# A change to a kernel

A Trainium2 kernel in raw Bass. Each change is traced through the code before it is run; then its result is given, and at the end why.

## The inputs

From the reference program:

~~~python
D_MODEL = 1024
BATCH = 1
SEQ = 256
DEPTH = 1
HEAD_DIM = 64
BLOCK_Q = 128
N_SB_HEADS = 4
DIL_PATTERNS = ((128, 1), (512, 4), (2048, 16))
N_DIL_GROUPS = len(DIL_PATTERNS)
N_DIL_HEADS = 4
N_FOX_HEADS = 4
N_DIFF_HEADS = 4
DIFF_QK_DIM = HEAD_DIM // 2
N_BRANCH = 4
BRANCH_WIDTH = 4 * HEAD_DIM
D_FF = 4 * D_MODEL
RMS_EPS = 1e-6
N_ALIBI = N_DIL_GROUPS * N_DIL_HEADS + N_DIFF_HEADS
SB_W = N_SB_HEADS * HEAD_DIM
DIL_W = N_DIL_GROUPS * N_DIL_HEADS * HEAD_DIM
FOX_W = N_FOX_HEADS * HEAD_DIM
DIFF_QK_W = N_DIFF_HEADS * 2 * DIFF_QK_DIM
DIFF_V_W = N_DIFF_HEADS * HEAD_DIM
GATE_W = N_BRANCH * D_MODEL
SPLIT_SIZES = (SB_W,) * 3 + (DIL_W,) * 3 + (FOX_W,) * 3 + (N_FOX_HEADS,) + (DIFF_QK_W, DIFF_QK_W, DIFF_V_W) + (GATE_W,)
D_IN = sum(SPLIT_SIZES)
SPLIT_OFFSETS = tuple(sum(SPLIT_SIZES[:i + 1]) for i in range(len(SPLIT_SIZES) - 1))
DEPTH_2 = 2
N_A_LAYERS = DEPTH_2 // 2
N_B_LAYERS = DEPTH_2 - N_A_LAYERS
RET_HEADS = 4
RET_CHUNK = 128
NSA_HEADS = 16
def setup_inputs(seed=0):
    out = dict(first_inputs(seed))
    for name, value in second_inputs(seed + 1).items():
        if name != "x":
            out[name + "_2"] = value
    return out
def setup_inputs(seed=0):
    import zlib
    import numpy as np
    out = dict(_drawn_inputs(seed))
    spreads = {}
    factors = {'lambda_q2': 3.128, 'lambda_k2': 2.994}
    for name, (base, spread) in spreads.items():
        noise = np.random.default_rng([zlib.crc32(name.encode()), seed]).standard_normal(out[name].shape)
        drawn = base * np.exp(spread * noise) if base else spread * noise
        out[name] = __import__('jax').numpy.asarray(drawn.astype(out[name].dtype))
    for name, factor in factors.items():
        out[name] = (out[name] * factor).astype(out[name].dtype)
    return out
~~~

## The kernel

This version passes the check below. Parts that the changes do not touch are left out, as marked.

~~~python
from contextlib import ExitStack
import numpy as np
import concourse.bass as bass
from concourse import mybir
F32 = mybir.dt.float32
F32R = mybir.dt.float32r
ALU = mybir.AluOpType
ACT = mybir.ActivationFunctionType
AX_X = mybir.AxisListType.X
P = 128
SEQ = 256
D = 1024
KT = D // P
TT = SEQ // P
HD = 64
CW = 256
CHUNK = KT * CW
SLOTS = 4
AHEAD = 3
EPS = 1e-6
MASKED = -1e30
N_CMP, CMP_LEN, CMP_STRIDE, CMP_HIDDEN = 15, 32, 16, 256
# ... lines 23 to 31 left out
START = {}
N_CHUNKS = 0
for _name, _n in PHASES:
    START[_name] = N_CHUNKS
# ... lines 36 to 39 left out
GROUP = {}
_g = 0
for _name, _n in PHASES:
    GROUP[_name] = _g
    _g += GROUP_COUNT[_name]
NORMS = ["mix", "mlp", "ret", "ffn0", "nsa", "ffn1"]
# ... lines 46 to 68 left out
def build(nc, io):
    with ExitStack() as ctx:
# ... lines 71 to 78 left out
        hh = sb("hh", [P, KT, SEQ], F32R)
        hl = sb("hl", [P, KT, SEQ], F32R)
        ident = sb("ident", [P, P])
        gains = sb("gains", [P, len(NORMS) + 1, KT])
# ... lines 83 to 98 left out
        negmax = sb("negmax", [P, 8, 8])
        rowsum = sb("rowsum", [P, 8, 8])
# ... lines 101 to 115 left out
        (v_b, s_b1, pt_b1, bias_b, ys1, og) = arena_after(
            after_gate, ("v_b", [P, 2, TT, CW], F32), ("s_b1", [P, 6 * CW], F32), ("pt_b1", [P, 3, 512], F32),
            ("bias_b", [P, 2, 4, SEQ], F32), ("ys1", [P, TT, D], F32), ("og", [P, 3, TT, CW], F32))
# ... lines 119 to 130 left out
        (ksw, vsw, nbias, cbias, ys2, relb, hot, stripsb, kct, vct, peb, hidc, pe_in, gate_n, o_n, gate_f) = arena(
            ("ksw", [HD, 2, GROUPS, SEQ], F32), ("vsw", [P, 2, TT, CW], F32), ("nbias", [P, 16, SEQ], F32),
            ("cbias", [P, TT, 16, N_CMP], F32), ("ys2", [P, TT, D], F32), ("relb", [33, 16], F32),
            ("hot", [33, 384], F32), ("stripsb", [16, 384], F32), ("kct", [HD, 60], F32),
            ("vct", [N_CMP, GROUPS, HD], F32), ("peb", [P, 2, 2], F32), ("hidc", [P, 2, 2, 60], F32),
            ("pe_in", [P, 2, 16, 2], F32), ("gate_n", [P, TT, 48], F32), ("o_n", [P, TT, CW], F32),
            ("gate_f", [48, SEQ], F32))
        after_nsa = 47 * 1024
        nq, ns, npt = arena_after(after_nsa, ("nq", [HD, 4, 4, SEQ], F32), ("ns", [P, 2, 6 * CW], F32),
                                  ("npt", [P, 3, 512], F32))
        kvh, kvl, rgh, rgl = arena_after(after_nsa, ("kvh", [P, KT, SEQ], F32R), ("kvl", [P, KT, SEQ], F32R),
# ... lines 142 to 148 left out
        aux = ctx.enter_context(nc.psum_tensor("aux", [P, 6, 512], F32))
# ... lines 150 to 157 left out
        turned, norm_hi, norm_lo = sem("turned"), sem("norm_hi"), sem("norm_lo")
        dve_step = sem("dve_step")
# ... lines 160 to 163 left out
        probs_max, probs_ready = sem("probs_max"), sem("probs_ready")
        probs_turned, pt_ready, pv_done, o_out = sem("probs_turned"), sem("pt_ready"), sem("pv_done"), sem("o_out")
        sb_l, sb_c, sb_e = sem("sb_l"), sem("sb_c"), sem("sb_e")
# ... lines 167 to 182 left out
        nsa_const, strip_mm, strip_out, strip_io, nbias_in = (sem("nsa_const"), sem("strip_mm"), sem("strip_out"),
                                                              sem("strip_io"), sem("nbias_in"))
        wg_ready, cb_out = sem("wg_ready"), sem("cb_out")
        gath, cmp_raw, cmp_turned, cmp_b, cmp_hid, cmp_kv, kct_out = (sem("gath"), sem("cmp_raw"), sem("cmp_turned"), sem("cmp_b"),
                                                                 sem("cmp_hid"), sem("cmp_kv"), sem("kct_out"))
        ng_mm, ng_out = sem("ng_mm"), sem("ng_out")
        n_scores, n_sout, n_max, n_exp, n_turn, n_pt, n_pv, n_o = (sem("n_scores"), sem("n_sout"), sem("n_max"), sem("n_exp"),
# ... lines 190 to 192 left out
        def group_out(engine, g):
            g = g if isinstance(g, At) else At(g)
            wait(engine, acc_out[g.mod(2)], g.div(2) + 1)
        def turned_back(k):
            return aux[:, k // 2, (k % 2) * SEQ:(k % 2 + 1) * SEQ].rearrange("p (t n) -> p t n", t=2)[:, :, ::-1]
# ... lines 198 to 206 stand in the diff
            c = c if isinstance(c, At) else At(c)
            if c.it is None and c.const >= N_CHUNKS:
                return
            s = c.mod(SLOTS)
            wait(act, full[s], (c.div(SLOTS) + 1) * 16)
            wait(act, mm_done, c - (SLOTS - 1))
            nc.scalar.activation(wh[:, s, :], raw[:, s, :], ACT.Copy).then_inc(hi_ready, 1)
        def split_lo(dve, c):
            c = c if isinstance(c, At) else At(c)
            if c.it is None and c.const >= N_CHUNKS:
                return
            s = c.mod(SLOTS)
            wait(dve, hi_ready, c + 1)
            nc.vector.tensor_tensor(wl[:, s, :], raw[:, s, :], wh[:, s, :].bitcast(F32),
                                    ALU.subtract).then_inc(lo_ready, 1)
# ... lines 222 to 228 left out
        def product_t(pe, c, g, ah, al, ready=None):
            c, g = (c if isinstance(c, At) else At(c)), (g if isinstance(g, At) else At(g))
            take(pe, c)
            bank, s = claim(pe, g), c.mod(SLOTS)
            for sub in range(2):
                out = bank[:, sub * SEQ:(sub + 1) * SEQ]
                for k in range(KT):
                    if ready and sub == 0:
                        pe.wait_ge(*ready(k))
                    cols = slice(k * CW + sub * P, k * CW + (sub + 1) * P)
                    mm(out, wh[:, s, cols], ah[:, k, :], start=(k == 0))
                    mm(out, wh[:, s, cols], al[:, k, :])
                    last = mm(out, wl[:, s, cols], ah[:, k, :], stop=(k == KT - 1))
            last.then_inc(mm_done, 1)
# ... lines 243 to 263 left out
        def norm_act_squares(act, n, x_waits):
            for t in range(TT):
                for s, v in x_waits(t):
                    act.wait_ge(s, v)
                nc.scalar.activation(xn[:, t, :], x[:, t, :], ACT.Square,
                                     accum_out=sums[:, t:t + 1]).then_inc(squares, 1)
# ... lines 270 to 278 left out
        def norm_dve_diagonals(dve, n):
            for t in range(TT):
                dve.wait_ge(rstd_ready, TT * n + t + 1)
                nc.vector.tensor_scalar(scale_d[:, t, :], ident[:], rstd[:, t:t + 1], None,
                                        ALU.mult).then_inc(diag_ready, 1)
        def norm_pe(pe, m):
            for t in range(TT):
                pe.wait_ge(diag_ready, TT * m + t + 1)
                for k in range(KT):
                    c0 = (k % 2) * SEQ + t * P
                    tr = mm(aux[:, k // 2, c0:c0 + P], x[:, t, k * P:(k + 1) * P], scale_d[:, t, :], start=True, stop=True)
                    if t == TT - 1 and k % 2:
                        tr.then_inc(turned, 1)
        def norm_act_hi(act, n, count, slot, dst):
            for k in range(KT):
                if k % 2 == 0:
                    act.wait_ge(turned, 4 * n + k // 2 + 1)
                nc.scalar.activation(dst[:, k, :], aux[:, k // 2, (k % 2) * SEQ:(k % 2 + 1) * SEQ], ACT.Copy,
                                     scale=gains[:, slot, k:k + 1]).then_inc(norm_hi, 1)
        def norm_dve_lo(dve, count, slot, dst, hi):
            for k in range(KT):
                if k % 2 == 0:
                    dve.wait_ge(norm_hi, KT * count + k + 2)
                nc.vector.scalar_tensor_tensor(dst[:, k, :], aux[:, k // 2, (k % 2) * SEQ:(k % 2 + 1) * SEQ],
                                               gains[:, slot, k:k + 1], hi[:, k, :].bitcast(F32),
                                               ALU.mult, ALU.subtract).then_inc(norm_lo, 1)
        def normed(before):
            return lambda k: (norm_lo, before + k + 1)
# ... lines 307 to 310 left out
        def _(sp):
# ... lines 312 to 314 left out
            sp.dma_start(gains[:], io["gains"]).then_inc(const_in, 16)
# ... lines 316 to 333 left out
        def _(pool):
            g = nc.gpsimd
            def load(dst, src, s):
                pool.dma_start(dst, src).then_inc(s, 16)
# ... lines 338 to 349 left out
            g.tensor_scalar(small[:, 0, :], small[:, 1, :], 1.0 / HD, EPS, ALU.mult, ALU.add).then_inc(rstd_step, 1)
# ... lines 351 to 360 left out
            def hid_lo_step(dst_l, full_value, dst_h, n):
                wait(pool, hid_hi, n + 1)
                g.tensor_tensor(dst_l, full_value, dst_h.bitcast(F32), ALU.subtract).then_inc(hid_lo, 1)
# ... lines 364 to 376 left out
            for h in range(RET_HEADS):
                for i in range(2):
                    n = 2 * h + i
                    group_out(pool, GROUP["ret"] + 6 * h + i)
                    dst = (rq, rk)[i]
# ... lines 382 to 384 left out
                    g.tensor_tensor(dst[:, 1, :], ra[:, 1, 0, :], ra[:, 0, 1, :], ALU.add).then_inc(rot_out, 1)
# ... lines 386 to 409 left out
            pool.wait_ge(mm_done, START["kv"])
# ... lines 411 to 418 left out
            pool.wait_ge(ng_mm, 1)
# ... lines 420 to 424 left out
            pool.wait_ge(nbias_in, 16)
            for t, n in ((0, first_late), (1, N_CMP)):
                key = CMP_LEN - 1 + P * (1 - t)
                ins = g.tensor_copy(cbias[:, t, :, 0:n], nbias[:, :, key:key + CMP_STRIDE * (n - 1) + 1:CMP_STRIDE])
            ins.then_inc(cb_out, 1)
# ... lines 430 to 435 left out
            ffn_pool(1)
            post(3)
        @block.scalar
# ... lines 439 to 448 stand in the diff
                act.wait_ge(f_in, 1)
                a.activation(fz[:, 1], fz[:, 0], ACT.Abs).then_inc(f_e, 1)
                act.wait_ge(f_e, 1)
                a.activation(fz[:, 1], fz[:, 1], ACT.Exp, scale=-1.0).then_inc(f_e, 1)
                act.wait_ge(f_e, 2)
                a.activation(fz[:, 1], fz[:, 1], ACT.Ln, bias=1.0).then_inc(f_e, 1)
            def q_out(p):
# ... lines 456 to 459 left out
                if p < 5:
                    for half in range(2):
                        ins = a.activation(
# ... lines 463 to 465 left out
                    ins.then_inc(acc_out[g % 2], 1)
                else:
                    act.wait_ge(scores_done, 5)
                    for head in range(4):
                        for comp in range(2):
                            ins = a.activation(q_b[0:32, (p + comp) % 2, head, :],
                                               bank[32 * head:32 * head + 32, comp * SEQ:(comp + 1) * SEQ],
                                               ACT.Copy, scale=32 ** -0.5)
                    ins.then_inc(acc_out[g % 2], 1)
            def v_out(p):
# ... lines 476 to 478 left out
                a.activation(v_b[:, p % 2].rearrange("p t n -> p (t n)"), acc[g % 2][:],
                             ACT.Copy).then_inc(acc_out[g % 2], 1)
            def exps(b):
                if b == 0:
                    t = pt_b1[:].rearrange("p a n -> p (a n)")
                    act.wait_ge(scores_out, 1)
                    a.activation(t, s_b1[:], ACT.Abs).then_inc(sb_l, 1)
                    act.wait_ge(sb_l, 1)
# ... lines 487 to 494 stand in the diff
                    for h in range(4):
                        w = P * (t + 1)
                        lo = h * P if t == 0 else 512 + h * SEQ
                        ins = a.activation(s_b1[:, lo:lo + w], s_b1[:, lo:lo + w], ACT.Exp,
                                           bias=negmax[:, b, 4 * t + h:4 * t + h + 1],
                                           accum_out=rowsum[:, b, 4 * t + h:4 * t + h + 1])
                ins.then_inc(probs_ready, 1)
            def pt_out(b):
                for j in range(3):
                    act.wait_ge(probs_turned, 3 * b + j + 1)
                    a.activation(pt_b1[:, j, :], aux[:, (3, 4, 0)[j], :], ACT.Copy).then_inc(pt_ready, 1)
            for p in range(6):
# ... lines 507 to 518 stand in the diff
                    a.activation(small[:, 2:5, :], small[:, 2:5, :], ACT.Exp).then_inc(act_step, 1)
            def gate_out(c):
                n = c - START["gates"]
                g = n + GROUP["gates"]
# ... lines 523 to 526 left out
            split_hi(act, c + 3)
            gate_out(At(c))
            pt_out(5)
# ... lines 530 to 542 left out
            for k in range(KT):
                if k % 2 == 0:
                    act.wait_ge(ys_turned, k // 2 + 1)
                a.activation(ysh1[:, k, :], aux[:, k // 2, (k % 2) * SEQ:(k % 2 + 1) * SEQ], ACT.Copy).then_inc(ys_hi, 1)
            for i in range(4):
                split_hi(act, START["branch"] + i + 3)
            for j in range(4):
                act.wait_ge(mix_ready, j + 1)
                a.activation(hh[:, 2 * j:2 * j + 2, :], gate[:, 2 * j:2 * j + 2, :], ACT.Copy).then_inc(norm_hi, 1)
            for i in range(4):
                split_hi(act, START["out"] + i + 3)
            def norm(n, extra, slot, dst, x_waits):
                norm_act_squares(act, n, x_waits)
                hi_part(n, slot, dst)
            def hi_part(n, slot, dst):
                m = n if n < 3 else n - 1
                for k in range(KT):
                    if k % 2 == 0:
                        act.wait_ge(turned, 4 * m + k // 2 + 1)
                    a.activation(dst[:, k, :], aux[:, k // 2, (k % 2) * SEQ:(k % 2 + 1) * SEQ], ACT.Copy,
                                 scale=gains[:, slot, k:k + 1]).then_inc(norm_hi, 1)
# ... lines 564 to 567 left out
            with act.Fori(0, 4) as it:
                for s in range(4):
# ... lines 570 to 577 left out
                    a.activation(hid1h[:, bass.ds((n * 2).value, 2), :], r1[:, s % 2, 1], ACT.Copy).then_inc(hid_hi, 1)
# ... lines 579 to 582 left out
            for h in range(RET_HEADS):
                c0, g0 = START["ret"] + 6 * h, GROUP["ret"] + 6 * h
                for i in range(6):
                    split_hi(act, c0 + i + 3)
                    g = g0 + i
                    if i in (2, 3):
                        act.wait_ge(mm_done, c0 + i + 1)
                        wait(act, ro_done, 2 * h)
                        a.activation(rv[:, :, (i - 2) * CW:(i - 1) * CW],
                                     acc[g % 2][:].rearrange("p (t n) -> p t n", t=2), ACT.Copy).then_inc(acc_out[g % 2], 1)
# ... lines 593 to 597 left out
                    if i == 4:
                        for t in range(TT):
                            act.wait_ge(ro_done, 2 * h + t + 1)
                            wait(act, ry_turned, 2 * h)
                            a.activation(ry[:, t, :], aux[:, 3 + t, :], ACT.Square,
                                         accum_out=small[:, 4, t:t + 1]).then_inc(ro_sq, 1)
                for kk in range(4):
                    if kk % 2 == 0:
                        act.wait_ge(ry_turned, 2 * h + kk // 2 + 1)
                    a.activation(yth[:, 4 * h + kk, :], aux[:, 1 + kk // 2, (kk % 2) * SEQ:(kk % 2 + 1) * SEQ],
                                 ACT.Copy).then_inc(yt_hi, 1)
            def post(n, name, per, junk):
                c0, g0 = START[name], GROUP[name]
                for cb in range(4):
# ... lines 612 to 616 left out
                    for t in range(TT):
                        a.activation(junk[:, t, 0:CW], acc[g % 2][:, t * CW:(t + 1) * CW], ACT.Square, scale=D ** -0.5,
                                     accum_out=psums[:, t, cb:cb + 1]
                                     ).then_inc(post_sq, 1)
            def ffn_act(layer):
                name = f"ffn_in_{layer}"
                n0 = 16 + FFN_KT * layer
                def one(c, g, n, s, tile, first):
# ... lines 625 to 627 left out
                    group_out(act, g)
                    a.activation(hid2h[:, tile, :], ft[:, s % 2:s % 2 + 1, :], ACT.Copy).then_inc(hid_hi, 1)
# ... lines 630 to 633 left out
                for s in range(20, 22):
                    one(At(START[name] + s), At(GROUP[name] + s), At(n0 + s), s, slice(s, s + 1), False)
            post(0, "ret_out", 2, ry)
            norm(4, 0, 3, hh, lambda t: [(post_done, t + 1)])
# ... lines 638 to 649 stand in the diff
                    act.wait_ge(ng_mm, 1)
                    a.activation(gate_f[:].rearrange("p (t n) -> p t n", t=2),
                                 aux[0:48, 0, 0:SEQ].rearrange("p (t n) -> p t n", t=2)[:, :, ::-1],
# ... lines 653 to 660 stand in the diff
                        a.activation(hidc[:, i, sub, :], aux[:, 2 + i, 64 * sub:64 * sub + 60], ACT.Silu,
                                     bias=peb[:, i, sub:sub + 1]).then_inc(cmp_hid, 1)
                g = GROUP["nsa_q"] + i
                act.wait_ge(mm_done, START["nsa_q"] + i + 1)
                bank = acc[g % 2]
                for half in range(2):
                    ins = a.activation(nq[:, i].rearrange("p (s h) (t n) -> p s h t n", h=2, t=2)[:, :, half],
                                       backwards(bank[HD * half:HD * half + HD, :]
# ... lines 669 to 697 stand in the diff
                a.activation(ysh2[:, k, :].rearrange("p (t n) -> p t n", t=2), turned_back(k), ACT.Copy).then_inc(nys_hi, 1)
            post(2, "nsa_out", 1, o_n)
            norm(6, 0, 5, hh, lambda t: [(post_done, 2 * TT + t + 1)])
            ffn_act(1)
            post(3, "ffn_out_1", 3, ft)
        @block.vector
        def _(dve):
            v = nc.vector
            steps = [0]
            def chain(ins):
                steps[0] += 1
                ins.then_inc(dve_step, 1)
# ... lines 710 to 718 stand in the diff
            v.tensor_copy(wfh[:], w_f[:]).then_inc(wf_ready, 1)
            dve.wait_ge(wf_ready, 1)
            v.tensor_tensor(wfl[:], w_f[:], wfh[:].bitcast(F32), ALU.subtract).then_inc(wf_ready, 1)
            def forget_z():
                dve.wait_ge(f_done, 1)
                v.tensor_scalar(fz[:, 0], aux[0:4, 4, 0:SEQ], b_f[:, 0:1], -1.0, ALU.add, ALU.mult).then_inc(f_in, 1)
            def forget_sums():
                dve.wait_ge(f_e, 3)
                chain(v.scalar_tensor_tensor(fz[:, 0], fz[:, 0], 0.0, fz[:, 1], ALU.max, ALU.add))
                chain(v.tensor_tensor_scan(cum[:, 1], fz[:, 0], fz[:, 0], 0.0, ALU.add, ALU.max))
                v.tensor_scalar(cum[:, 0], cum[:, 1], -1.0, None, ALU.mult).then_inc(cum_out, 1)
# ... lines 730 to 732 left out
            def k_out(p):
# ... lines 734 to 737 left out
                if p < 5:
                    for half in range(2):
                        ins = v.tensor_copy(k_b[:, p % 2].rearrange("p (s h) n -> p s h n", h=2)[:, :, half, :],
                                            bank[HD * half:HD * half + HD, :].rearrange("p (s n) -> p s n", s=2))
                    ins.then_inc(acc_out[g % 2], 1)
                else:
                    dve.wait_ge(scores_done, 5)
                    for head in range(4):
                        for comp in range(2):
                            ins = v.tensor_copy(k_b[0:32, (p + comp) % 2, head, :],
                                                bank[32 * head:32 * head + 32, comp * SEQ:(comp + 1) * SEQ])
                    ins.then_inc(acc_out[g % 2], 1)
            def heads(ap):
                return ap.rearrange("p (h n) -> p h n", h=4)
            def softmax_in(b):
# ... lines 753 to 755 left out
                bias = bias_b[:, b % 2]
                chain(v.tensor_tensor(heads(s_b1[:, 0:512]), heads(aux[:, 0, :]), bias[:, :, P:SEQ], ALU.add))
                ins = v.tensor_tensor(s_b1[:, 512:1536].rearrange("p (h n) -> p h n", h=4),
                                      aux[:, 1:3, :].rearrange("p a (h n) -> p (a h) n", h=2), bias, ALU.add)
                ins.then_inc(scores_out, 1)
                dve.wait_ge(scores_out, b + 1)
                if b == 0:
# ... lines 763 to 765 left out
                    for tt in range(TT):
                        for h in range(4):
                            w = P * (tt + 1)
                            lo = h * P if tt == 0 else 512 + h * SEQ
                            seg = t[:, lo:lo + w][:, ::-1]
                            ins = v.tensor_tensor_scan(seg, seg, seg, 0.0, ALU.add, ALU.max)
                    chain(ins)
                    v.tensor_tensor(s_b1[:], s_b1[:], t, ALU.subtract).then_inc(sb_e, 1)
                    return
                v.tensor_reduce(negmax[:, b, 0:4], heads(s_b1[:, 0:512]), AX_X, ALU.max, negate=True).then_inc(probs_max, 1)
                v.tensor_reduce(negmax[:, b, 4:8], heads(s_b1[:, 512:1536]), AX_X, ALU.max, negate=True).then_inc(probs_max, 1)
# ... lines 777 to 784 left out
            def attn_out(b):
# ... lines 786 to 790 left out
                elif b == 4:
                    chain(v.reciprocal(coef[:, 4, :], rowsum[:, 4, :]))
                    v.tensor_tensor(cols(ys1, 2), o_bank(), per_row(coef[:, 4, :]), ALU.mult).then_inc(o_out, 1)
                elif b == 5:
                    chain(v.reciprocal(coef[:, 5, :], rowsum[:, 5, :]))
                    v.tensor_tensor(og_of(0), o_bank(), per_row(coef[:, 5, :]), ALU.mult).then_inc(o_out, 1)
                else:
                    chain(v.reciprocal(coef[:, 6, :], rowsum[:, 6, :]))
                    chain(v.tensor_scalar(coef[:, 7, :], coef[:, 6, :], lam[:, 5:6], None, ALU.mult))
                    v.tensor_tensor(og_of(1), o_bank(), per_row(coef[:, 7, :]), ALU.mult).then_inc(o_out, 1)
            def dilated():
# ... lines 802 to 805 left out
                for i in range(3):
                    ins = v.tensor_tensor(small[:, 2 + i, :], m, negmax[:, 1 + i, :], ALU.subtract)
                ins.then_inc(sb_c, 1)
                dve.wait_ge(act_step, 2)
                for i in range(3):
                    ins = v.tensor_tensor(small[:, 5 + i, :], small[:, 2 + i, :], rowsum[:, 1 + i, :], ALU.mult)
# ... lines 812 to 815 left out
                for i in range(3):
                    ins = v.tensor_tensor(coef[:, i, :], small[:, 2 + i, :], small[:, 6, :], ALU.mult)
                chain(ins)
                for i in range(3):
                    ins = v.tensor_tensor(og_of(i), og_of(i), per_row(coef[:, i, :]), ALU.mult)
# ... lines 821 to 823 left out
            def differential():
# ... lines 825 to 832 left out
                v.tensor_tensor(cols(ys1, 3), og_of(1), per_row(small[:, 3, :]), ALU.mult).then_inc(ys_ready, 1)
# ... lines 834 to 864 left out
            for n in range(4):
                split_lo(dve, START["branch"] + n + 3)
                for j in range(4):
# ... lines 868 to 877 left out
                    if n == 3:
# ... lines 879 to 882 left out
                        dve.wait_ge(norm_hi, KT + j + 1)
                        v.tensor_tensor(hl[:, 2 * j:2 * j + 2, :], aa, hh[:, 2 * j:2 * j + 2, :].bitcast(F32),
                                        ALU.subtract).then_inc(norm_lo, 1)
            def add_to_x(name, per):
                c0, g0 = START[name], GROUP[name]
# ... lines 888 to 895 left out
            def lo_part(slot, dst, hi, before):
                for k in range(KT):
                    if k % 2 == 0:
                        dve.wait_ge(norm_hi, before + k + 2)
                    v.scalar_tensor_tensor(dst[:, k, :], aux[:, k // 2, (k % 2) * SEQ:(k % 2 + 1) * SEQ],
                                           gains[:, slot, k:k + 1], hi[:, k, :].bitcast(F32),
                                           ALU.mult, ALU.subtract).then_inc(norm_lo, 1)
# ... lines 903 to 905 left out
            with dve.Fori(0, 4) as it:
                for s in range(4):
# ... lines 908 to 914 left out
                    v.tensor_tensor(r1[:, s % 2, 1], rr, rr, ALU.mult).then_inc(sq_ready, 1)
# ... lines 916 to 918 left out
            for t in range(TT):
                v.scalar_tensor_tensor(x[:, t, :], x[:, t, :], rstd[:, t:t + 1], grow1[:], ALU.mult,
                                       ALU.mult).then_inc(first_done, 1)
# ... lines 922 to 924 left out
            for h in range(RET_HEADS):
                c0, g0 = START["ret"] + 6 * h, GROUP["ret"] + 6 * h
                for i in range(6):
# ... lines 928 to 936 left out
                    if i == 2:
# ... lines 938 to 940 left out
                        v.tensor_tensor(rst[:, SEQ:384], aux[:, 0, SEQ:384], decay[:, h, 0:P], ALU.mult).then_inc(st_out, 1)
                for t in range(TT):
# ... lines 943 to 947 left out
                    v.scalar_tensor_tensor(ry[:, t, :], aux[:, 3 + t, :], small[:, 5, t:t + 1], rg[:, t, :],
                                           ALU.mult, ALU.mult).then_inc(ro_y, 1)
                for kk in range(4):
                    if kk % 2 == 0:
                        dve.wait_ge(yt_hi, 4 * h + kk + 2)
                    v.tensor_tensor(ytl[:, 4 * h + kk, :], aux[:, 1 + kk // 2, (kk % 2) * SEQ:(kk % 2 + 1) * SEQ],
                                    yth[:, 4 * h + kk, :].bitcast(F32), ALU.subtract).then_inc(yt_lo, 1)
            def post(n, name, per, mixed, grow):
                c0, g0 = START[name], GROUP[name]
# ... lines 957 to 991 left out
            post(0, "ret_out", 2, mixed0, grow0)
            norm_dve_diagonals(dve, 4)
            lo_part(3, hl, hh, 28)
# ... lines 995 to 1007 stand in the diff
                dve.wait_ge(mm_done, kv + i + 1)
                if i:
                    dve.wait_ge(gath, 4 * i)
                bank = acc[g % 2]
                for half in range(2):
                    for sh in range(2):
                        ins = v.tensor_copy(
                            t2[HD * sh:HD * sh + HD].rearrange("p (s h) n -> p s h n", h=2)[:, :, half, 0:SEQ - sh],
                            bank[HD * half:HD * half + HD, :].rearrange("p (s n) -> p s n", s=2)[:, :, sh:SEQ])
                ins.then_inc(acc_out[g % 2], 1)
# ... lines 1018 to 1029 left out
                v.tensor_tensor(rgl[:, i, :, 60:62], pe_in[:, i], rgh[:, i, :, 60:62].bitcast(F32), ALU.subtract).then_inc(gath, 1)
            def plain_k(i, dst):
                g = g0 + i
                dve.wait_ge(mm_done, kv + i + 1)
                for half in range(2):
                    ins = v.tensor_copy(dst.rearrange("p (s h) n -> p s h n", h=2)[:, :, half, :],
                                        acc[g % 2][HD * half:HD * half + HD, :].rearrange("p (s n) -> p s n", s=2))
                ins.then_inc(acc_out[g % 2], 1)
            def plain_v(i, dst):
                g = g0 + i
                dve.wait_ge(mm_done, kv + i + 1)
                v.tensor_copy(dst.rearrange("p t n -> p (t n)"), acc[g % 2][:]).then_inc(acc_out[g % 2], 1)
            def cmp_bias(j):
                dve.wait_ge(cmp_turned, j + 1)
                v.tensor_copy(peb[:, j, 0:2], aux[:, 2 + j, 60:125:64]).then_inc(cmp_b, 1)
# ... lines 1045 to 1050 left out
            v.tensor_tensor(wgl[:], w_gate[:], wgh[:].bitcast(F32), ALU.subtract).then_inc(wg_ready, 1)
# ... lines 1052 to 1055 left out
            split_lo(dve, kv + 5)
# ... lines 1057 to 1059 left out
            split_lo(dve, kv + 6)
            plain_v(3, vsw[:, 0])
            split_lo(dve, kv + 7)
            plain_k(4, ksw[:, 1])
            split_lo(dve, kv + 8)
            plain_v(5, vsw[:, 1])
            for j in range(2):
# ... lines 1067 to 1086 stand in the diff
                    chain(v.tensor_tensor(heads(nsb[:, 0:512]), heads(aux[:, 0, :]), bias[:, :, P:SEQ], ALU.add))
                    v.tensor_tensor(nsb[:, 512:1536].rearrange("p (h n) -> p h n", h=4),
                                    aux[:, 1:3, :].rearrange("p a (h n) -> p (a h) n", h=2), bias, ALU.add
                                    ).then_inc(n_sout, 1)
                    dve.wait_ge(n_sout, b + 1)
# ... lines 1092 to 1098 stand in the diff
                                    cbias[:, :, 4 * g:4 * g + 4, :], ALU.add).then_inc(n_sout, 1)
                    dve.wait_ge(n_sout, b + 1)
# ... lines 1101 to 1106 stand in the diff
                cc = coef[:, b % 2, :]
                which = (1, 2, 0)[kind]
                chain(v.tensor_scalar(small[:, 0, :], rowsum[:, b % 4, :], 1.1754944e-38, None, ALU.max))
                chain(v.reciprocal(small[:, 1, :], small[:, 0, :]))
                gg = gate_n[:, :, 12 * g:12 * g + 12].rearrange("p t (h b) -> p t h b", b=3)[:, :, :, which]
                chain(v.tensor_tensor(cc.rearrange("p (t h) -> p t h", t=2),
                                      small[:, 1, :].rearrange("p (t h) -> p t h", t=2), gg, ALU.mult))
                dst = cols(ys2, g)
                if kind == 0:
                    v.tensor_tensor(dst, o_bank(), per_row(cc), ALU.mult).then_inc(n_o, 1)
                else:
                    tmp = o_n[:].rearrange("p t (h d) -> p t h d", h=4)
                    v.tensor_tensor(tmp, o_bank(), per_row(cc), ALU.mult).then_inc(n_o, 1)
                    dve.wait_ge(n_o, b + 1)
                    ins = v.tensor_tensor(dst, dst, tmp, ALU.add)
                    if b == 11:
# ... lines 1123 to 1129 stand in the diff
                    n_softmax(b + 2)
                n_out(b)
            for k in range(KT):
                if k % 2 == 0:
                    dve.wait_ge(nys_hi, k + 2)
                v.tensor_tensor(ysl2[:, k, :].rearrange("p (t n) -> p t n", t=2), turned_back(k),
                                ysh2[:, k, :].bitcast(F32).rearrange("p (t n) -> p t n", t=2), ALU.subtract).then_inc(nys_lo, 1)
            post(2, "nsa_out", 1, mixed1, growb)
            norm_dve_diagonals(dve, 6)
            lo_part(5, hl, hh, 52)
# ... lines 1140 to 1142 left out
        def _(pe):
# ... lines 1144 to 1183 left out
            def turn(b):
                turn_probs(s_b1, probs_ready, b + 1, probs_turned)
            def pv(b):
# ... lines 1187 to 1189 left out
                for h in range(4):
                    vh = lambda kt: v_b[:, p % 2, kt, h * HD:(h + 1) * HD]
                    if h == 0:
                        pe.wait_ge(pt_ready, 3 * b + 3)
                    mm(aux[:, 5, h * HD:(h + 1) * HD], pt_b1[:, 0, h * P:(h + 1) * P], vh(0), start=True, stop=True)
                    out = aux[:, 5, 256 + h * HD:256 + (h + 1) * HD]
                    mm(out, pt_b1[:, 1, h * P:(h + 1) * P], vh(0), start=True)
                    last = mm(out, pt_b1[:, 2, h * P:(h + 1) * P], vh(1), stop=True)
                last.then_inc(pv_done, 1)
            for p in range(6):
                product_t(pe, 3 * p, GROUP["qkv"] + 3 * p, hh, hl, None if p else normed(0))
                if p == 0:
# ... lines 1202 to 1210 stand in the diff
            c, g = START["gates"], GROUP["gates"]
            product_t(pe, c, g, hh, hl)
            turn(5)
            product_t(pe, c + 1, g + 1, hh, hl)
            pv(5)
            scores(6)
            product_t(pe, c + 2, g + 2, hh, hl)
            turn(6)
            product_t(pe, c + 3, g + 3, hh, hl)
# ... lines 1220 to 1267 left out
            for h in range(RET_HEADS):
                c0, g0 = START["ret"] + 6 * h, GROUP["ret"] + 6 * h
# ... lines 1270 to 1301 left out
            def ffn_pe(layer, before):
                i0, g0 = START[f"ffn_in_{layer}"], GROUP[f"ffn_in_{layer}"]
                with pe.Fori(0, 5) as it:
                    for s in range(4):
                        product_t(pe, At(i0 + s, 4, it), At(g0 + s, 4, it), hh, hl, None if s else normed(before))
                for s in range(20, 22):
                    product_t(pe, i0 + s, g0 + s, hh, hl)
                o0, g0 = START[f"ffn_out_{layer}"], GROUP[f"ffn_out_{layer}"]
                for cb in range(4):
                    for i in range(3):
                        product_n(pe, o0 + 3 * cb + i, g0 + cb, hid2h, hid2l, KT * i, min(KT, FFN_KT - KT * i), FFN_KT,
                                  None if cb else lambda k: (hid_lo, 2 + 16 + FFN_KT * layer + k + 1))
            norm_pe(pe, 3)
# ... lines 1315 to 1321 stand in the diff
            few_rows(wgh, wgl, 48, 0).then_inc(ng_mm, 1)
            mm(aux[0:16, 4, 0:384], relb[:], hot[:], start=True, stop=True).then_inc(strip_mm, 1)
            product_t(pe, kv + 1, g0 + 1, kvh, kvl)
            product_t(pe, kv + 2, g0 + 2, kvh, kvl)
            product_n(pe, kv + 3, g0 + 3, kvh, kvl)
            product_t(pe, kv + 4, g0 + 4, kvh, kvl)
            product_n(pe, kv + 5, g0 + 5, kvh, kvl)
# ... lines 1329 to 1355 left out
            for sub in range(2):
                mm(aux[0:HD, 4, 0:60], w2k[:, sub, :], hidc[:, 0, sub, :], start=(sub == 0), stop=(sub == 1))
            for g in range(GROUPS):
                for sub in range(2):
                    last = mm(aux[0:N_CMP, 5, g * HD:(g + 1) * HD], hidc[:, 1, sub, g * N_CMP:(g + 1) * N_CMP],
                              w2v[:, sub, :], start=(sub == 0), stop=(sub == 1))
            last.then_inc(cmp_kv, 1)
            product_t(pe, START["nsa_q"] + 2, GROUP["nsa_q"] + 2, hh, hl)
            pe.wait_ge(kct_out, 1)
# ... lines 1365 to 1373 stand in the diff
                for h in range(4):
                    for t in range(TT):
                        toks = slice(t * P, (t + 1) * P)
                        if kind == 2:
                            out, rhs = aux[:, 0, (t * 4 + h) * N_CMP:(t * 4 + h + 1) * N_CMP], kct[:, g * N_CMP:(g + 1) * N_CMP]
# ... lines 1379 to 1381 left out
                            rhs = ksw[:, kind, g, 0:P * (t + 1)]
                        last = mm(out, nq[:, g, h, toks], rhs, start=True, stop=True)
                last.then_inc(n_scores, 1)
# ... lines 1385 to 1393 stand in the diff
                            lo = h * P if j == 0 else 512 + h * SEQ + (j - 1) * P
                            tr = nc.tensor.transpose(n_turn_bank(j)[:, h * P:(h + 1) * P], s[:, lo:lo + P], ident[:])
                    tr.then_inc(n_turn, 1)
            def n_pv_of(b):
# ... lines 1398 to 1400 left out
                for h in range(4):
                    o0, o1 = aux[:, 5, h * HD:(h + 1) * HD], aux[:, 5, 256 + h * HD:256 + (h + 1) * HD]
                    if kind == 2:
                        mm(o0, npt[0:N_CMP, 0, h * P:(h + 1) * P], vct[:, g, :], start=True, stop=True)
                        last = mm(o1, npt[0:N_CMP, 1, h * P:(h + 1) * P], vct[:, g, :], start=True, stop=True)
                    else:
                        vv = lambda kt: vsw[:, kind, kt, g * HD:(g + 1) * HD]
                        mm(o0, npt[:, 0, h * P:(h + 1) * P], vv(0), start=True, stop=True)
# ... lines 1409 to 1416 stand in the diff
                    n_scores_of(b + 2)
                n_pv_of(b)
            turn_ys(ys2, nys_turned, nys_ready)
# ... lines 1420 to 1431 left out
def shape_constants():
# ... lines 1433 to 1438 left out
    bias = [tiles(dist > 0, zero)]
# ... lines 1440 to 1467 left out
def lay_out(a):
# ... lines 1469 to 1498 left out
    kv = a["kv_w_2"]
# ... lines 1500 to 1543 left out
~~~

## The check

Each version is built for the chip and then run in the instruction-level simulator with its race detector on. The run must end, and the outputs must be finite and agree with the reference within bounds. A version can fail by a data race, a semaphore race, a deadlock, NaN or inf, wrong values, a read of memory that it has not written, or a refusal by the build. The simulator fills memory that was never written with NaN and refuses most reads of bytes that still belong to an earlier tile.

## Change 1, to the kernel above

~~~diff
--- before.py
+++ after.py
@@ -198,9 +198,9 @@
         def n_turn_bank(j):
             return acc[0][:, :] if j == 2 else aux[:, 3 + j, :]
         def n_turns_before(b):
-            return 3 * min(b, 8) + 2 * max(b - 8, 0)
+            return 8 * (b // 3) + 3 * (b % 3)
         def n_batch(b):
-            return (b // 2, b % 2) if b < 8 else (b - 8, 2)
+            return b // 3, b % 3
         def backwards(ap):
             return ap[:, :, :, ::-1]
         def split_hi(act, c):
@@ -439,10 +439,11 @@
         def _(act):
             a = nc.scalar
             norm_act_squares(act, 0, lambda t: [(x_in[t], 16)])
-            for c in range(AHEAD):
-                split_hi(act, c)
+            split_hi(act, 0)
             act.wait_ge(const_in, 16 * 2)
             norm_act_hi(act, 0, 0, 0, hh)
+            for c in range(1, AHEAD):
+                split_hi(act, c)
             def forget_act():
                 act.wait_ge(dve_step, 2)
                 a.activation(lam[:, 2:4], lam[:, 0:2], ACT.Exp).then_inc(act_step, 1)
@@ -487,8 +488,6 @@
                     a.activation(t, t, ACT.Exp, scale=-1.0).then_inc(sb_l, 1)
                     act.wait_ge(sb_l, 2)
                     a.activation(t, t, ACT.Ln, bias=1.0).then_inc(sb_l, 1)
-                    act.wait_ge(sb_e, 1)
-                    a.activation(s_b1[:], s_b1[:], ACT.Exp).then_inc(probs_ready, 1)
                     return
                 act.wait_ge(probs_max, 2 * b)
                 for t in range(TT):
@@ -507,12 +506,17 @@
                 split_hi(act, 3 * p + 3)
                 q_out(p)
                 split_hi(act, 3 * p + 4)
-                if p:
+                if p == 0:
+                    forget_act()
+                if p == 1:
+                    act.wait_ge(sb_e, 1)
+                    a.activation(s_b1[:], s_b1[:], ACT.Exp).then_inc(probs_ready, 1)
+                if p > 1:
                     pt_out(p - 1)
-                else:
-                    forget_act()
                 split_hi(act, 3 * p + 5)
                 v_out(p)
+                if p == 1:
+                    pt_out(0)
                 exps(p)
                 if p == 4:
                     act.wait_ge(sb_c, 1)
@@ -638,12 +642,14 @@
             ffn_act(0)
             post(1, "ffn_out_0", 3, ft)
             norm_act_squares(act, 5, lambda t: [(post_done, TT + t + 1)])
-            for k in range(0, KT, 2):
-                act.wait_ge(turned, 4 * 4 + k // 2 + 1)
-                for slot, dst in ((6, kvh), (4, hh)):
-                    for kk in (k, k + 1):
-                        a.activation(dst[:, kk, :], aux[:, kk // 2, (kk % 2) * SEQ:(kk % 2 + 1) * SEQ], ACT.Copy,
-                                     scale=gains[:, slot, kk:kk + 1]).then_inc(norm_hi, 1)
+            for slot, dst in ((6, kvh), (4, hh)):
+                for k in range(KT):
+                    if k % 2 == 0:
+                        act.wait_ge(turned, 4 * 4 + k // 2 + 1)
+                        if slot == 4:
+                            act.wait_ge(norm_lo, 36 + k + 2)
+                    a.activation(dst[:, k, :], aux[:, k // 2, (k % 2) * SEQ:(k % 2 + 1) * SEQ], ACT.Copy,
+                                 scale=gains[:, slot, k:k + 1]).then_inc(norm_hi, 1)
             for i in range(6):
                 split_hi(act, START["kv"] + i + 3)
                 if i == 1:
@@ -653,8 +659,23 @@
                                  ACT.Sigmoid).then_inc(ng_out, 1)
             for i in range(4):
                 split_hi(act, START["cmp"] + i + 3)
+            def n_exps(b):
+                act.wait_ge(n_max, b + 1)
+                for t in range(TT):
+                    for h in range(4):
+                        if b % 3 == 2:
+                            lo, w = (t * 4 + h) * N_CMP, N_CMP
+                        else:
+                            w = P * (t + 1)
+                            lo = h * P if t == 0 else 512 + h * SEQ
+                        ins = a.activation(ns[:, b % 2, lo:lo + w], ns[:, b % 2, lo:lo + w], ACT.Exp,
+                                           bias=negmax[:, b % 4, 4 * t + h:4 * t + h + 1],
+                                           accum_out=rowsum[:, b % 4, 4 * t + h:4 * t + h + 1])
+                ins.then_inc(n_exp, 1)
             for i in range(4):
                 split_hi(act, START["nsa_q"] + i + 3)
+                if i == 3:
+                    n_exps(0)
                 if i < 2:
                     act.wait_ge(cmp_b, i + 1)
                     for sub in range(2):
@@ -669,29 +690,15 @@
                                                  .rearrange("p (s t n) -> p s t n", s=2, t=2)),
                                        ACT.Copy, scale=HD ** -0.5)
                 ins.then_inc(acc_out[g % 2], 1)
-            def n_exps(b):
-                act.wait_ge(n_max, b + 1)
-                for t in range(TT):
-                    for h in range(4):
-                        if b >= 8:
-                            lo, w = (t * 4 + h) * N_CMP, N_CMP
-                        else:
-                            w = P * (t + 1)
-                            lo = h * P if t == 0 else 512 + h * SEQ
-                        ins = a.activation(ns[:, b % 2, lo:lo + w], ns[:, b % 2, lo:lo + w], ACT.Exp,
-                                           bias=negmax[:, b % 4, 4 * t + h:4 * t + h + 1],
-                                           accum_out=rowsum[:, b % 4, 4 * t + h:4 * t + h + 1])
-                ins.then_inc(n_exp, 1)
-            n_exps(0)
             for b in range(12):
-                if b + 1 < 12:
-                    n_exps(b + 1)
-                for j in range(3 if b < 8 else 2):
+                for j in range(3 if b % 3 < 2 else 2):
                     act.wait_ge(n_turn, n_turns_before(b) + j + 1)
-                    if b >= 8:
+                    if b % 3 == 2:
                         a.activation(npt[0:N_CMP, j, :], aux[0:N_CMP, 3 + j, :], ACT.Copy).then_inc(n_pt, 1)
                     else:
                         a.activation(npt[:, j, :], n_turn_bank(j), ACT.Copy).then_inc(n_pt, 1)
+                if b + 1 < 12:
+                    n_exps(b + 1)
             for k in range(KT):
                 if k % 2 == 0:
                     act.wait_ge(nys_turned, k // 2 + 1)
@@ -710,9 +717,10 @@
                 dve.wait_ge(dve_step, steps[0])
             dve.wait_ge(const_in, 16 * 2)
             norm_dve_diagonals(dve, 0)
-            for c in range(AHEAD):
+            split_lo(dve, 0)
+            norm_dve_lo(dve, 0, 0, hl, hh)
+            for c in range(1, AHEAD):
                 split_lo(dve, c)
-            norm_dve_lo(dve, 0, 0, hl, hh)
             dve.wait_ge(table_in, 16 * 7)
             chain(v.tensor_tensor(lamp[:], lams[:, 0:4:2, :], lams[:, 1:4:2, :], ALU.mult))
             chain(v.tensor_reduce(lam[:, 0:2], lamp[:], AX_X, ALU.add))
@@ -995,13 +1003,8 @@
             ffn_dve(0)
             post(1, "ffn_out_0", 3, mixed2, grow2)
             norm_dve_diagonals(dve, 5)
-            for k in range(0, KT, 2):
-                dve.wait_ge(norm_hi, 36 + 2 * k + 4)
-                for slot, dst, hi in ((6, kvl, kvh), (4, hl, hh)):
-                    for kk in (k, k + 1):
-                        v.scalar_tensor_tensor(dst[:, kk, :], aux[:, kk // 2, (kk % 2) * SEQ:(kk % 2 + 1) * SEQ],
-                                               gains[:, slot, kk:kk + 1], hi[:, kk, :].bitcast(F32),
-                                               ALU.mult, ALU.subtract).then_inc(norm_lo, 1)
+            lo_part(6, kvl, kvh, 36)
+            lo_part(4, hl, hh, 36 + KT)
             kv, g0 = START["kv"], GROUP["kv"]
             def t2_take(i):
                 g = g0 + i
@@ -1067,20 +1070,11 @@
                 split_lo(dve, START["cmp"] + 2 * j + 3)
                 split_lo(dve, START["cmp"] + 2 * j + 4)
                 cmp_out(j)
-            for i in range(4):
-                split_lo(dve, START["nsa_q"] + i + 3)
-                if i < 2:
-                    cmp_bias(i)
-                if i == 2:
-                    dve.wait_ge(cmp_kv, 1)
-                    v.tensor_copy(kct[:], aux[0:HD, 4, 0:60])
-                    v.tensor_copy(vct[:], aux[0:N_CMP, 5, 0:256].rearrange("p (g d) -> p g d", g=4)).then_inc(kct_out, 1)
-            dve.wait_ge(ng_mm, 2)
-            chain(v.tensor_copy(gate_n[:].rearrange("p t n -> p (t n)"), aux[:, 4, 0:96]))
-            dve.wait_ge(nbias_in, 16)
             def n_softmax(b):
                 g, kind = n_batch(b)
                 dve.wait_ge(n_scores, b + 1)
+                if b == 0:
+                    dve.wait_ge(nbias_in, 16)
                 nm, nsb = negmax[:, b % 4, :], ns[:, b % 2]
                 if kind < 2:
                     bias = nbias[:, 4 * g:4 * g + 4, :]
@@ -1092,7 +1086,7 @@
                     v.tensor_reduce(nm[:, 0:4], heads(nsb[:, 0:512]), AX_X, ALU.max, negate=True)
                     v.tensor_reduce(nm[:, 4:8], heads(nsb[:, 512:1536]), AX_X, ALU.max, negate=True).then_inc(n_max, 1)
                 else:
-                    if b == 8:
+                    if b == 2:
                         dve.wait_ge(cb_out, 1)
                     s = nsb[:, 0:120].rearrange("p (t h n) -> p t h n", t=2, h=4)
                     v.tensor_tensor(s, aux[:, 0, 0:120].rearrange("p (t h n) -> p t h n", t=2, h=4),
@@ -1101,6 +1095,18 @@
                     chain(v.tensor_reduce(nm, nsb[:, 0:120].rearrange("p (t n) -> p t n", n=N_CMP), AX_X, ALU.max,
                                           negate=True))
                     v.tensor_scalar(nm, nm, 1e20, None, ALU.min).then_inc(n_max, 1)
+            for i in range(4):
+                if i == 3:
+                    dve.wait_ge(ng_mm, 2)
+                    chain(v.tensor_copy(gate_n[:].rearrange("p t n -> p (t n)"), aux[:, 4, 0:96]))
+                    n_softmax(0)
+                split_lo(dve, START["nsa_q"] + i + 3)
+                if i < 2:
+                    cmp_bias(i)
+                if i == 2:
+                    dve.wait_ge(cmp_kv, 1)
+                    v.tensor_copy(kct[:], aux[0:HD, 4, 0:60])
+                    v.tensor_copy(vct[:], aux[0:N_CMP, 5, 0:256].rearrange("p (g d) -> p g d", g=4)).then_inc(kct_out, 1)
             def n_out(b):
                 g, kind = n_batch(b)
                 dve.wait_ge(n_pv, b + 1)
@@ -1123,7 +1129,6 @@
                         ins.then_inc(nys_ready, 1)
                     else:
                         chain(ins)
-            n_softmax(0)
             n_softmax(1)
             for b in range(12):
                 if b + 2 < 12:
@@ -1202,9 +1207,11 @@
                     pe.wait_ge(wf_ready, 2)
                     few_rows(wfh, wfl, 4, 4).then_inc(f_done, 1)
                 product_t(pe, 3 * p + 1, GROUP["qkv"] + 3 * p + 1, hh, hl)
-                if p:
+                if p > 1:
                     turn(p - 1)
                 product_n(pe, 3 * p + 2, GROUP["qkv"] + 3 * p + 2, hh, hl)
+                if p == 1:
+                    turn(0)
                 if p:
                     pv(p - 1)
                 scores(p)
@@ -1315,7 +1322,7 @@
             ffn_pe(0, 28)
             norm_pe(pe, 4)
             kv, g0 = START["kv"], GROUP["kv"]
-            product_t(pe, kv, g0, kvh, kvl, lambda k: (norm_lo, 36 + 4 * (k // 2) + k % 2 + 1))
+            product_t(pe, kv, g0, kvh, kvl, normed(36))
             pe.wait_ge(nsa_const, 16 * 5)
             pe.wait_ge(wg_ready, 2)
             pe.wait_ge(norm_lo, 36 + 2 * KT)
@@ -1365,9 +1372,6 @@
             for t in range(TT):
                 tr = nc.tensor.transpose(aux[:, 4, t * 48:(t + 1) * 48], gate_f[:, t * P:(t + 1) * P], ident[0:48, 0:48])
             tr.then_inc(ng_mm, 1)
-            product_t(pe, START["nsa_q"] + 3, GROUP["nsa_q"] + 3, hh, hl)
-            for i in range(4):
-                group_out(pe, GROUP["nsa_q"] + i)
             def n_scores_of(b):
                 g, kind = n_batch(b)
                 wait(pe, n_sout, b)
@@ -1385,9 +1389,9 @@
             def n_turn_of(b):
                 pe.wait_ge(n_exp, b + 1)
                 s = ns[:, b % 2]
-                for j in range(3 if b < 8 else 2):
+                for j in range(3 if b % 3 < 2 else 2):
                     for h in range(4):
-                        if b >= 8:
+                        if b % 3 == 2:
                             lo = (j * 4 + h) * N_CMP
                             tr = nc.tensor.transpose(aux[0:N_CMP, 3 + j, h * P:(h + 1) * P], s[:, lo:lo + N_CMP], ident[:])
                         else:
@@ -1409,8 +1413,12 @@
                         mm(o1, npt[:, 1, h * P:(h + 1) * P], vv(0), start=True)
                         last = mm(o1, npt[:, 2, h * P:(h + 1) * P], vv(1), stop=True)
                 last.then_inc(n_pv, 1)
+            for i in range(3):
+                group_out(pe, GROUP["nsa_q"] + i)
             n_scores_of(0)
+            product_t(pe, START["nsa_q"] + 3, GROUP["nsa_q"] + 3, hh, hl)
             n_scores_of(1)
+            group_out(pe, GROUP["nsa_q"] + 3)
             for b in range(12):
                 n_turn_of(b)
                 if b + 2 < 12:
~~~

### Trace

1. The diff in order.
 - `n_turns_before`, `n_batch`: NSA batch order becomes group-major (g = b//3, kind = b%3).
 - ACT start: `split_hi(0)`, then `norm_act_hi`, then chunks 1, 2.
 - `exps(0)`: the last Exp on `s_b1` leaves.
 - ACT loop: that Exp goes to p=1 after `split_hi(7)`; `pt_out(0)` goes after `v_out(1)`.
 - ACT norm 5: all of slot 6 (`kvh`), then slot 4 (`hh`) behind `norm_lo`.
 - `n_exps` moves up; `n_exps(0)` is issued at i=3; `n_exps(b+1)` follows the `npt` copies.
 - DVE start: the matching reorder.
 - DVE: two `lo_part` calls replace the paired loop.
 - DVE: `n_softmax(0)` and `gate_n` go to i=3; the `nbias_in` and `cb_out` waits move.
 - PE: `turn(0)` after product 5; `normed(36)`; `n_scores_of(0)` before product nsa_q+3; `b >= 8` tests become `b % 3`.

2. Turn counts. `8 * (b // 3) + 3 * (b % 3)`: b=0 gives 0, b=1 gives 3, b=2 gives 6, b=3 gives 8, b=11 gives 30, and 12 gives 32. Increments are 3, 3, 2 per group, so the prefix sums are 3, 6, 8, which agree. The printed loops in `n_turn_of` and on ACT use 3 or 2 by the same test. The head of `n_pv_of` is left out; whether it holds its own count cannot be seen.

3. Accumulation into `ys2`. Kind 0 writes `dst`; kinds 1 and 2 add. Group 0 now runs b=0, 1, 2, so the write is first. Is the b=0 write ordered before the b=1 add on DVE? It carries `n_o`, and the add sits behind `dve.wait_ge(n_o, b + 1)` = 2, which needs both increments. The b=1 add is chained before b=2. b=11 is (3, 2), so `if b == 11` is still in the add branch and is the last add.

4. Startup. PE product 0 needs `lo_ready` for chunk 0 and `norm_lo` 1..8. ACT gives hi 0, then `norm_hi` 1..8; DVE gives lo 0, then `norm_lo`. Chunks 1 and 2 follow on both engines in the same order. `split_hi(1)` and `split_hi(2)` wait only on DMA and a non-positive `mm_done`. No cycle. PE reads chunk 1 only after `take`, so the delay costs nothing in correctness.

5. Layer-one Exp. Could p=1 work before it need `probs_ready` 1? ACT runs `split_hi(6)` (mm_done 3), `q_out(1)` (product 3), `split_hi(7)` (mm_done 4). PE now issues products 3, 4 and 5 before `turn(0)`, so none of these waits on the Exp. `sb_e` needs DVE's `softmax_in(0)`, which needs `sb_l` 3 from `exps(0)`, issued earlier on ACT.

6. Then `split_hi(8)` needs mm_done 5, `v_out(1)` needs product 5, and product 5 needs lo of chunk 5 and the bank of group 3, emptied by `q_out(1)`. `pt_out(0)` then waits `probs_turned` 1..3 from `turn(0)`, and `pv(0)` waits `pt_ready` 3. The DVE loop body is left out; even with `attn_out(0)` blocking early in its p=1 trip, products up to 5 need only lo 3, 4, 5. Chunk 8's DMA reuses slot 0 after chunk 4, also split by then.

7. Memory in that region. `pt_b1` is scratch for batch 0 until `v.tensor_tensor(s_b1[:], s_b1[:], t, ...)` increments `sb_e`; `pt_out(0)` comes after ACT's wait on `sb_e`. `softmax_in(1)` rewrites `s_b1` after `scores(1)`, which PE issues after `turn(0)`; the Trainium skill's TensorE page says matmuls complete in program order. Bank 0 holds turn j=2; `scores(1)` rewrites it only after `pv(0)` saw `pt_ready` 3. `v_b` slot 0 is rewritten by `v_out(2)`, after product 8, past `pv(0)`. `exps(1)` waits `probs_max` 2, and batch 0 returns before any `probs_max`. `pt_out(p - 1)` for p>1 matches `turn(p - 1)`; each batch is turned once.

8. Norm 5, PSUM. The hazard is ACT and DVE reading one aux bank together: the Trainium skill's PSUM page counts read against read on one bank and quadrant as a collision. Slot 6: ACT reads bank 0 (k=0,1), reaching `norm_hi` 38; DVE waits `before + k + 2` = 38. Slot 4, k=0: ACT waits `norm_lo` 38, both DVE reads of bank 0. k=6: 44, both reads of bank 3. DVE's second pass waits 44+k+2, so 46 at k=0 and 52 at k=6. Every bank handoff is closed in both directions.

9. The counts: the removed loop also started at 36, and the next caller uses 52 = 36+16. PE's `normed(36)` waits 36+k+1, the order in which `kvl[:, k]` now completes. PE still waits `norm_lo` 52 before `few_rows` writes bank 0 and reads `hh`. `norm_lo` rises only on DVE in this stretch, so ACT's new wait is not ambiguous. ACT's wait at 38 depends on slot-6 work already issued: no cycle.

10. Early `n_scores_of(0)`. It reads `nq[:, 0]` and `ksw`; PE waits `group_out` for nsa_q 0..2 and `kct_out`. Banks 0, 1, 2: bank 0's gate logits are read before `gate_f` is transposed; bank 2's readers are `cmp_bias(0)` and ACT's Silu, whose `hidc` feeds the `cmp_kv` matmuls earlier on PE. The exact PE waits there are left out, but those consumers are unchanged.

11. Does the interleave lock? DVE at i=3 waits `ng_mm` 2 (transposes precede scores 0), then `n_scores` 1, `nbias_in`. ACT at i=3 issues `split_hi(nsa_q+6)` (mm_done nsa_q+3, products 0..2), then `n_exps(0)` on `n_max` 1. PE meanwhile runs product nsa_q+3, whose lo came at DVE i=0 and whose bank came from ACT i=1. ACT then drains it. DVE's `split_lo(nsa_q+6)` finds its hi issued before `n_exps(0)`. All advance.

12. Space overlay. `ns` lies 16 KiB into `after_nsa`, past `nq`, where `kvh` and `kvl` also fill 16 KiB, so `ns` covers `rgh`/`rgl`. Is DVE's earlier write to `ns` still late enough? It follows `n_scores` 1, which follows every cmp product on PE. `rowsum` and `negmax` slots 0 have no reader then.

13. Steady loop. PE: turn(b), scores(b+2), pv(b). ACT: pt(b), exps(b+1). DVE: softmax(b+2), out(b). For b=0: exps(0) precedes, turn(0), pt(0); softmax(1) needs scores(1), issued before turn(0); exps(1) needs softmax(1); turn(1) needs exps(1). Nothing points back. `ns[b % 2]` is rewritten by softmax(b+2) after scores(b+2), behind turn(b). Scores(b+2) waits `n_sout` b+2, so banks 0..2 are read out; kind 2 increments `n_sout` once too. `rowsum[(b+1) % 4]` is rewritten after `n_out(b-3)`, since softmax(b+1) follows it on DVE.

14. `acc[0]` for j=2: first written by turn(0), after `group_out(pe, GROUP["nsa_q"] + 3)` and +2. Bank 4: `gate_n` is chained before softmax(0), whose `n_max` gates `n_exp` 1 and thus turn(0). Kind 2 reads only partitions 0..14 of `npt`, which its own copies write. `cbias` first use moves to b=2, and the wait moves to `if b == 2`. Before b=0, `nbias` is covered by the moved wait.

15. Weighing. Each moved read has its wait moved with it, and no fault is seen in the printed lines. The riskiest new access is ACT's slot-4 read of the aux banks while DVE still runs slot 6; `act.wait_ge(norm_lo, 36 + k + 2)` closes it. The residue is the left-out head of `n_pv_of` and the DVE loop of layer one. The forecast is a pass.

Verdict before the run: it passes the check (chance of passing: 88 in 100).

### Result

The version passed the check.

## Why change 1 passed

A near version failed with a data race:

~~~text
PsumBankConflict: PSUM bank conflict (core 0): PE WRITE(aux) and the earlier DVE READ(aux) both use PSUM bank 6, partitions 0-31, and nothing orders them: the earlier instruction is DVE instruction #497 and engine PE is only synchronized with DVE instructions through #495.
Prior Instruction I-2820 : DVE TensorCopy wait:S[ng_mm]>=2 out=[dt.float32@gate_n_set:[[96, 128], [1, 96]]] in=[dt.float32@aux_set+2048:[[3072, 128], [1, 96]]]  update:S[dve_step]++1
[cut]
~~~

From that version to this one:

~~~diff
--- before.py
+++ after.py
@@ -489,6 +489,4 @@
                     act.wait_ge(sb_l, 2)
                     a.activation(t, t, ACT.Ln, bias=1.0).then_inc(sb_l, 1)
-                    act.wait_ge(sb_e, 1)
-                    a.activation(s_b1[:], s_b1[:], ACT.Exp).then_inc(probs_ready, 1)
                     return
                 act.wait_ge(probs_max, 2 * b)
@@ -509,10 +507,15 @@
                 q_out(p)
                 split_hi(act, 3 * p + 4)
-                if p:
+                if p == 0:
+                    forget_act()
+                if p == 1:
+                    act.wait_ge(sb_e, 1)
+                    a.activation(s_b1[:], s_b1[:], ACT.Exp).then_inc(probs_ready, 1)
+                if p > 1:
                     pt_out(p - 1)
-                else:
-                    forget_act()
                 split_hi(act, 3 * p + 5)
                 v_out(p)
+                if p == 1:
+                    pt_out(0)
                 exps(p)
                 if p == 4:
@@ -1095,4 +1098,6 @@
             for i in range(4):
                 if i == 3:
+                    dve.wait_ge(ng_mm, 2)
+                    chain(v.tensor_copy(gate_n[:].rearrange("p t n -> p (t n)"), aux[:, 4, 0:96]))
                     n_softmax(0)
                 split_lo(dve, START["nsa_q"] + i + 3)
@@ -1103,6 +1108,4 @@
                     v.tensor_copy(kct[:], aux[0:HD, 4, 0:60])
                     v.tensor_copy(vct[:], aux[0:N_CMP, 5, 0:256].rearrange("p (g d) -> p g d", g=4)).then_inc(kct_out, 1)
-            dve.wait_ge(ng_mm, 2)
-            chain(v.tensor_copy(gate_n[:].rearrange("p t n -> p (t n)"), aux[:, 4, 0:96]))
             def n_out(b):
                 g, kind = n_batch(b)
~~~

The place that could most easily have broken is bank 4 of `aux`, in the tail of the `nsa_q` products. PE puts the transposed gates there and raises `ng_mm` to 2; DVE reads them with `v.tensor_copy(gate_n[:].rearrange("p t n -> p (t n)"), aux[:, 4, 0:96])`; the first turn, `n_turn_of(0)`, then rewrites the bank as `aux[:, 3 + j, :]` with j=1. PE's guard in `n_turn_of(0)` is `pe.wait_ge(n_exp, b + 1)`, and its chain runs back through `n_exps(0)` and `n_max` 1 to `n_softmax(0)` on DVE. So through this chain the gate copy is covered only if it comes before `n_softmax(0)` raises `n_max`. This version puts it there, at `if i == 3:`.

The near version left `dve.wait_ge(ng_mm, 2)` and the copy after the loop, behind `n_softmax(0)`. Its message names that instruction: `DVE TensorCopy wait:S[ng_mm]>=2` into `gate_n_set`, update `dve_step`, with PE synchronized with DVE only through #495 while the copy is #497. The PE write is not named; likely it is a transpose of turn 0 into bank 4. In the kernel before the change the copy also preceded `n_softmax(0)`, which protected it. The Exp and `pt_out(0)` hunks differ too, but the message does not point at them.

The trace in hindsight. The forecast was right, and step 14 decided it: "`gate_n` is chained before softmax(0), whose `n_max` gates `n_exp` 1 and thus turn(0)" is exactly the order the near version lacked. Step 15 ranked another access as riskiest, the slot-4 reads behind `norm_lo`; that wait does close its own hazard, since 36 + k + 2 gives 38 at k=0 and 44 at k=6 as counted.

Turn counts 0, 3, 6, 8, 30, 32 recount correctly.

Step 2 rested on the left-out head of `n_pv_of`, step 6 on the left-out DVE loop body, step 10 on left-out PE waits, and step 12 on `arena_after` placing buffers from the same base. The pass settles these doubts for the simulator only; a chip run is not run.

To carry over. When a softmax or other producer is moved earlier, check which unrelated PSUM reads on the same engine used to precede it: a later PE write to their bank may be ordered after them only through that producer's semaphore.
